# A change to a kernel

A Trainium2 kernel in Tile. Each change is traced through the code before it is run; then its result is given, and at the end why.

## The inputs

From the reference program:

~~~python
D_MODEL = 1024
BATCH = 1
SEQ = 512
DEPTH = 2
GRID_W = 64
CTX_LEN = 256
N_MIXERS = 2
NORM_EPS = 1e-6
FFN_HIDDEN = -(-8 * D_MODEL // (3 * 256)) * 256
LRU_WIDTH = D_MODEL
LRU_BLOCK = 256
LRU_BLOCKS = LRU_WIDTH // LRU_BLOCK
CONV_W = 4
CONV_LEFT = 1
RG_C = 8.0
MLA_HEADS = 8
Q_LORA = 384
KV_LORA = 256
QK_NOPE = 128
QK_ROPE = 64
V_HEAD = 128
SM_SCALE = (QK_NOPE + QK_ROPE) ** -0.5
Q_BLOCK = 128
ROPE_THETA = 10000.0
kernel_name = 'hybrid_rglru_mla_prefix_dit'
_drawn_inputs = setup_inputs
def setup_inputs(seed: int = 0) -> dict:
    key = jax.random.key(seed)
    ks = jax.random.split(key, 24)
    f32 = jnp.float32
    n_lru = (DEPTH + 1) // 2
    n_mla = DEPTH // 2
    r = LRU_WIDTH
    def nrm(k, shape, fan_in):
        return jax.random.normal(k, shape, f32) * fan_in ** -0.5
    def gain(k, shape):
        return 1.0 + 0.05 * jax.random.normal(k, shape, f32)
    a0 = jax.random.uniform(ks[14], (n_lru, 2, r), f32, 0.9, 0.999)
    s = a0 ** (1.0 / RG_C)
    lam = jnp.log(s) - jnp.log1p(-s)
    return {
        'x': jax.random.normal(ks[0], (BATCH, SEQ, D_MODEL), f32),
        'c': jax.random.normal(ks[1], (BATCH, D_MODEL), f32),
        'ctx': jax.random.normal(ks[2], (BATCH, CTX_LEN, D_MODEL), f32),
        'c_ctx': jax.random.normal(ks[3], (D_MODEL,), f32),
        'ada_w': nrm(ks[4], (DEPTH, D_MODEL, 6 * D_MODEL), D_MODEL),
        'ada_b': 0.01 * jax.random.normal(ks[5], (DEPTH, 6 * D_MODEL), f32),
        'norm_mix_g': gain(ks[6], (DEPTH, D_MODEL)),
        'norm_ffn_g': gain(ks[7], (DEPTH, D_MODEL)),
        'ffn_w_in': nrm(ks[8], (DEPTH, D_MODEL, 2 * FFN_HIDDEN), D_MODEL),
        'ffn_w_out': nrm(ks[9], (DEPTH, FFN_HIDDEN, D_MODEL), FFN_HIDDEN),
        'lru_w_in': nrm(ks[10], (n_lru, D_MODEL, 2 * r), D_MODEL),
        'lru_conv_w': nrm(ks[11], (n_lru, CONV_W, r), CONV_W),
        'lru_conv_b': 0.01 * jax.random.normal(ks[12], (n_lru, r), f32),
        'lru_gate_w': nrm(ks[13], (n_lru, 2, 2, LRU_BLOCKS, LRU_BLOCK, LRU_BLOCK), LRU_BLOCK),
        'lru_gate_b': 0.01 * jax.random.normal(ks[15], (n_lru, 2, 2, r), f32),
        'lru_lambda': lam,
        'lru_w_out': nrm(ks[16], (n_lru, r, D_MODEL), r),
        'mla_w_in': nrm(ks[17], (n_mla, D_MODEL, Q_LORA + KV_LORA + QK_ROPE), D_MODEL),
        'mla_q_norm_g': gain(ks[18], (n_mla, Q_LORA)),
        'mla_kv_norm_g': gain(ks[19], (n_mla, KV_LORA)),
        'mla_w_uq': nrm(ks[20], (n_mla, Q_LORA, MLA_HEADS * (QK_NOPE + QK_ROPE)), Q_LORA),
        'mla_w_ukv': nrm(ks[21], (n_mla, KV_LORA, MLA_HEADS * (QK_NOPE + V_HEAD)), KV_LORA),
        'mla_w_o': nrm(ks[22], (n_mla, MLA_HEADS * V_HEAD, D_MODEL), MLA_HEADS * V_HEAD),
        'final_norm_g': gain(ks[23], (D_MODEL,)),
    }
def setup_inputs(seed=0):
    import zlib
    import numpy as np
    out = dict(_drawn_inputs(seed))
    spreads = {}
    factors = {'norm_ffn_g': 2.865,
     'lru_conv_b': 2.921,
     'lru_gate_b': 8.0,
     'mla_q_norm_g': 8.0,
     'mla_kv_norm_g': 8.0}
    for name, (base, spread) in spreads.items():
        noise = np.random.default_rng([zlib.crc32(name.encode()), seed]).standard_normal(out[name].shape)
        drawn = base * np.exp(spread * noise) if base else spread * noise
        out[name] = jnp.asarray(drawn.astype(out[name].dtype))
    for name, factor in factors.items():
        out[name] = (out[name] * factor).astype(out[name].dtype)
    return out
~~~

## The kernel

This version passes the check below. Parts that the changes do not touch are left out, as marked.

~~~python
import math
from contextlib import ExitStack
import concourse.bass as bass
import concourse.tile as tile
from concourse import mybir
from concourse.masks import make_identity
from concourse._compat import with_exitstack
F32 = mybir.dt.float32
F32R = mybir.dt.float32r
AF = mybir.ActivationFunctionType
ALU = mybir.AluOpType
AX = mybir.AxisListType
P = 128
D = 1024
KT = D // P
SEQ = 512
CTX = 256
T = SEQ + CTX
NT = T // P
HID = 2816
EPS = 1e-6
HEADS = 8
NOPE = 128
ROPE = 64
SM_SCALE = (NOPE + ROPE) ** -0.5
LAT = slice(0, SEQ)
CTXS = slice(SEQ, T)
PARTS = (LAT, CTXS)
NB_W = 4
NB_RAW = 2
NB_ADA = 2
class Stream:
    def __init__(self, nc, raw_pool, w_pool):
        self.nc, self.raw_pool, self.w_pool = nc, raw_pool, w_pool
        self.loads, self.units = [], []
        self.loaded = self.split = self.base = 0
        self.raw, self.tiles, self.freed = {}, {}, set()
    def load(self, cols, emit):
        self.loads.append([cols, emit, 0])
        return len(self.loads) - 1
    def unit(self, load, n, pieces):
        self.units.append((load, n, pieces))
        self.loads[load][2] += 1
        return len(self.units) - 1
    def fill(self):
        while self.loaded < len(self.loads) and self.loaded < min(self.raw, default=self.loaded) + NB_RAW:
            cols, emit, _ = self.loads[self.loaded]
            t = self.raw_pool.tile([P, 2048], F32, name=f"raw{self.loaded}", tag="raw")
            emit(t)
            self.raw[self.loaded] = t
            self.loaded += 1
    def advance(self, limit=1 << 30):
        nc = self.nc
        while self.split < min(len(self.units), self.base + NB_W, limit):
            i = self.split
            load, n, pieces = self.units[i]
            raw = self.raw[load]
            hi = self.w_pool.tile([P, 1024], F32R, name=f"wh{i}", tag="wh")
            lo = self.w_pool.tile([P, 1024], F32R, name=f"wl{i}", tag="wl")
            for dst, src in pieces:
                nc.scalar.activation(dst(hi), src(raw), AF.Copy)
            for dst, src in pieces:
                nc.vector.tensor_tensor(dst(lo), src(raw), dst(hi).bitcast(F32), op=ALU.subtract)
            self.tiles[i] = (hi, lo)
            self.split += 1
            self.loads[load][2] -= 1
            if self.loads[load][2] == 0:
                del self.raw[load]
                self.fill()
    def get(self, i):
        return self.tiles[i]
    def done(self, i):
        self.freed.add(i)
        while self.base in self.freed:
            self.freed.discard(self.base)
            del self.tiles[self.base]
            self.base += 1
        self.advance()
HOOK = None
@with_exitstack
def kernel_body(ctx, tc, x, c, ctx_in, c_ctx, ada_w, ada_b, norm_mix_g, norm_ffn_g, ffn_w_in,
# ... lines 82 to 86 left out
    def hook(name, ap):
        if HOOK is not None:
            HOOK(nc, name, ap)
    const = ctx.enter_context(tc.tile_pool(name="const", bufs=1))
    raw_pool = ctx.enter_context(tc.tile_pool(name="raw", bufs=NB_RAW))
    w_pool = ctx.enter_context(tc.tile_pool(name="w", bufs=NB_W))
    big = ctx.enter_context(tc.tile_pool(name="big", bufs=1))
    tmp = ctx.enter_context(tc.tile_pool(name="tmp", bufs=2))
    hstack, adastack = ExitStack(), ExitStack()
    hpool = hstack.enter_context(tc.tile_pool(name="h0", bufs=1, side="right"))
    hh = hpool.tile([P, KT, T], F32R, name="hh0")
    hl = hpool.tile([P, KT, T], F32R, name="hl0")
    ada_pool = adastack.enter_context(tc.tile_pool(name="ada", bufs=NB_ADA, side="right"))
    psm = ctx.enter_context(tc.tile_pool(name="psm", bufs=3, space=bass.MemoryType.PSUM))
    psa = ctx.enter_context(tc.tile_pool(name="psa", bufs=1, space=bass.MemoryType.PSUM))
    psx = ctx.enter_context(tc.tile_pool(name="psx", bufs=1, space=bass.MemoryType.PSUM))
    def ps_main(name):
        return psm.tile([P, 1024], F32, name=name, tag="main")
    def ps_aux(name):
        return psx.tile([P, 512], F32, name=name, tag="aux")
    ident = const.tile([P, P], F32, name="ident")
    make_identity(nc, ident)
    ones = const.tile([P, P], F32, name="ones")
    nc.vector.memset(ones, 1.0)
    ctx.enter_context(tc.manual_schedule())
    rows_c = const.tile([16, P], F32, name="rows_c")
    rows_b = const.tile([P, P], F32, name="rows_b")
    rows_d = const.tile([101, P], F32, name="rows_d")
    nc.scalar.dma_start(rows_c[0:8, :], c.rearrange("o (k p) -> (o k) p", p=P))
    nc.scalar.dma_start(rows_c[8:16, :], c_ctx.rearrange("(k p) -> k p", p=P))
    xload = ExitStack()
    xpool = xload.enter_context(tc.tile_pool(name="xload", bufs=1))
    xtok = xpool.tile([P, NT, D], F32, name="xtok")
# ... lines 120 to 123 left out
    NQ, QK = 4, 2
    ada0_tiles = {}
    def ada0_load(q):
        for kq in range(KT // QK):
            t = xpool.tile([P, QK, 2, 256], F32, name=f"ada0_{q}_{kq}", tag="ada0", bufs=4)
            for ch in range(2):
                c0 = ch * D + q * 256
                nc.sync.dma_start(t[:, :, ch, :], ada_w[0, kq * QK * P:(kq + 1) * QK * P, c0:c0 + 256]
                                  .rearrange("(k p) n -> p k n", p=P))
            ada0_tiles[q, kq] = t
# ... lines 134 to 136 left out
    def ada_fill():
        while ada_state["loaded"] < len(adas) and ada_state["loaded"] < ada_state["used"] + NB_ADA:
            i = ada_state["loaded"]
            l, ch, k = adas[i]
            t = ada_pool.tile([P, 1024], F32, name=f"ada{i}", tag="ada")
            nc.scalar.dma_start(t, ada_w[l, k * P:(k + 1) * P, ch * D:(ch + 1) * D])
            ada_tiles[i] = t
            ada_state["loaded"] += 1
# ... lines 145 to 147 left out
    for lo_, hi_, src in (
        (0, 8, final_norm_g.rearrange("(r p) -> r p", p=P)),
        (8, 40, lru_conv_w.rearrange("o w (r p) -> (o w r) p", p=P)),
        (40, 48, lru_conv_b.rearrange("o (r p) -> (o r) p", p=P)),
        (48, 80, lru_gate_b.rearrange("o d g (r p) -> (o d g r) p", p=P)),
        (80, 96, lru_lambda.rearrange("o d (r p) -> (o d r) p", p=P)),
# ... lines 154 to 157 left out
    st = Stream(nc, raw_pool, w_pool)
    def flat(t):
        return t[:, :]
    def std_units(w, col0, ncols, row0=0, kt=KT, ucols=P):
        ln = st.load(kt * ncols, lambda t: nc.sync.dma_start(
            t[:, :kt * ncols].rearrange("p (k n) -> p k n", k=kt),
            w[row0:row0 + kt * P, col0:col0 + ncols].rearrange("(k p) n -> p k n", p=P)))
        ids = []
        for u in range(ncols // ucols):
            dst = lambda t: t[:, :kt * ucols].rearrange("p (k n) -> p k n", k=kt)
            src = lambda t, u=u: t[:, :kt * ncols].rearrange("p (k n) -> p k n", k=kt)[
                :, :, u * ucols:(u + 1) * ucols]
            ids.append(st.unit(ln, kt * ucols, [(dst, src)]))
        return ids
    u_units, gate_units = [None] * 4, [None] * 4
    g_units, lo_units = [[None] * 2 for _ in range(4)], [[None] * 2 for _ in range(4)]
    def lru_out_unit(n, half):
        return std_units(lru_w_out[0], half * 512, 512, row0=n * 256, kt=2, ucols=512)[0]
    def lru_gate_units(n):
        ids = []
        def emit(t):
            for d in range(2):
                for g in range(2):
                    nc.sync.dma_start(
                        t[:, (d * 2 + g) * 512:(d * 2 + g + 1) * 512].rearrange("p (k n) -> p k n", k=2),
                        lru_gate_w[0, d, g, n].rearrange("(k p) n -> p k n", p=P))
        ln = st.load(2048, emit)
        for d in range(2):
            ids.append(st.unit(ln, 1024, [(flat, lambda t, d=d: t[:, d * 1024:(d + 1) * 1024])]))
        return ids
    FILL = (
        ((("g", 0, 1),), (("g", 1, 0),), (("g", 1, 1),), (), ()),
        ((("o", 0, 0),), (("g", 2, 0),), (("o", 0, 1),), (("g", 2, 1),), ()),
        ((("o", 1, 0),), (("g", 3, 0),), (("o", 1, 1),), (), ()),
        ((("o", 2, 0),), (("g", 3, 1),), (), (("o", 2, 1),), ()),
    )
    def fill_units(f):
        kind, n, i = f
        if kind == "g":
            g_units[n][i], = std_units(lru_w_in[0], n * 256 + i * P, P)
        else:
            lo_units[n][i] = lru_out_unit(n, i)
    for n in range(4):
        u_units[n] = std_units(lru_w_in[0], D + n * 256, 256)
        if n == 0:
            fill_units(("g", 0, 0))
        for f in FILL[n][0]:
            fill_units(f)
        gate_units[n] = lru_gate_units(n)
        for fs in FILL[n][1:]:
            for f in fs:
                fill_units(f)
    for i in range(2):
        fill_units(("o", 3, i))
    HPH = (8, 8, 6)
    ffn_units = [[], []]
    def add_ffn(l):
        h0 = 0
        for nh in HPH:
            ins = []
            for j in range(0, nh, 2):
                gu = std_units(ffn_w_in[l], (h0 + j) * P, 256)
                uu = std_units(ffn_w_in[l], HID + (h0 + j) * P, 256)
                ins += [(gu[0], uu[0]), (gu[1], uu[1])]
            outs = []
            for m in range(0, KT, 2):
                outs += std_units(ffn_w_out[l], m * P, 256, row0=h0 * P, kt=nh)
            ffn_units[l].append((ins, outs))
            h0 += nh
    add_ffn(0)
    mla = {}
    def add_mla():
# ... lines 230 to 260 left out
        mla["wo"].append(wo_units(1))
    def wo_units(half):
        ids = []
        for q in range(2):
            ids += std_units(mla_w_o[0], q * 512, 512, row0=half * 512, kt=4, ucols=256)
        return ids
    add_mla()
    add_ffn(1)
    cols_b = const.tile([P, P], F32, name="cols_b")
    cols_d = const.tile([P, 101], F32, name="cols_d")
    csil = const.tile([P, KT, 32], F32, name="csil")
    dve.memset(csil, 0.0)
    srow = const.tile([16, P], F32, name="srow")
    act.activation(srow, rows_c, AF.Silu)
    pt = ps_aux("pt_c")
    pe.transpose(pt[:, :16], srow, ident[:16, :16])
    dve.tensor_copy(csil[:, :, 0], pt[:, 0:8])
    dve.tensor_copy(csil[:, :, 1], pt[:, 8:16])
    mod = const.tile([P, 2, 6, 2, KT], F32, name="mod")
    gm = const.tile([P, 4, 2, KT], F32, name="gm")
# ... lines 281 to 286 left out
    def ada0_step(q, kq):
        if kq == 0:
            ada_ps["q"] = psa.tile([P, 512], F32, name=f"psada0{q}", tag="ada")
        ps = ada_ps["q"]
        t = ada0_tiles.pop((q, kq)).rearrange("p k c n -> p k (c n)")
        for k2 in range(QK):
            k = kq * QK + k2
            for j in range(4):
                pe.matmul(ps[32 * j:32 * j + 32, :P], csil[:, k, :], t[:, k2, j * P:(j + 1) * P],
                          start=k == 0, stop=k == KT - 1)
    def ada0_evac(q):
        sb = tmp.tile([P, 256], F32, name=f"ada0sb{q}", tag="adasb", bufs=1)
        act.activation(sb[:, :P], ada_ps["q"][:, :P], AF.Copy)
        px = ps_aux(f"ada0x{q}")
        pe.transpose(px[:, :P], sb[:, :P], ident)
        pv = px[:, :P].rearrange("p (h j r) -> p h j r", h=2, j=2)
        for v in range(2):
            for ch in range(2):
                dve.tensor_tensor(mod[:, 0, ch, v, 2 * q:2 * q + 2], pv[:, ch, :, v],
                                  adab(0, ch)[:, 2 * q:2 * q + 2], op=ALU.add)
            dve.scalar_tensor_tensor(gm[:, 0, v, 2 * q:2 * q + 2], mod[:, 0, 1, v, 2 * q:2 * q + 2], 1.0,
                                     gcol(0)[:, 2 * q:2 * q + 2], op0=ALU.add, op1=ALU.mult)
# ... lines 309 to 311 left out
        i, l, ch, sb = ada_state["evac"]
# ... lines 313 to 320 left out
        if ch in (1, 4):
# ... lines 322 to 325 left out
    def ada_step(n=1):
        for _ in range(n):
            ada_evac()
            i = ada_state["used"]
            if i >= len(adas):
                return
            ada_fill()
            l, ch, k = adas[i]
            if k == 0:
                ada_ps[0] = psa.tile([P, 512], F32, name=f"psada{i}", tag="ada")
            ps = ada_ps[0]
            t = ada_tiles.pop(i)
            for j in range(4):
                pe.matmul(ps[32 * j:32 * j + 32, :256], csil[:, k, :], t[:, j * 256:(j + 1) * 256],
                          start=k == 0, stop=k == KT - 1)
            ada_state["used"] += 1
            if k == KT - 1:
                sb = tmp.tile([P, 256], F32, name=f"adasb{i}", tag="adasb", bufs=1)
                act.activation(sb, ps[:, :256], AF.Copy)
                ada_state["evac"] = (i, l, ch, sb)
    def ada_until(l, ch):
        n = (l * 6 + ch - 1) * KT - ada_state["used"]
        if n > 0:
            ada_step(n)
        if n >= 0:
            ada_evac()
    xT = big.tile([P, KT, T], F32, name="xT")
    ss6 = const.tile([P, NT], F32, name="ss6")
# ... lines 354 to 362 left out
    sp = const.tile([P, 16], F32, name="sp")
    lam = cols_d[:, 80:96]
    t1 = const.tile([P, 16], F32, name="t1")
    t2 = const.tile([P, 16], F32, name="t2")
    t3 = const.tile([P, 16], F32, name="t3")
# ... lines 368 to 375 left out
    for kk in (13, 11, 9, 7, 5, 3, 1):
# ... lines 377 to 381 left out
    m4 = const.tile([P, 16], F32, name="m4")
    p4 = const.tile([P, 16], F32, name="p4")
    m8 = const.tile([P, 16], F32, name="m8")
# ... lines 385 to 387 left out
    gbh = const.tile([P, 32], F32, name="gbh")
# ... lines 389 to 397 left out
    CTXG, LATG = (1, CTXS), (0, LAT)
    HALF0, HALF1 = (0, slice(0, 256)), (0, slice(256, SEQ))
    rst = const.tile([P, NT], F32, name="rst")
    acc = big.tile([P, T], F32, name="acc")
    def tiles_of(s):
        return range(s.start // P, s.stop // P)
    def rstd(ss, dst, n):
        dve.tensor_scalar(dst, ss, 1.0 / n, EPS, op0=ALU.mult, op1=ALU.add)
        act.activation(dst, dst, AF.Sqrt)
        dve.reciprocal(dst, dst)
    def col_rstd(sq, s, n, name):
        px = ps_aux(f"cst_{name}")
        r = tiles_of(s)
        for i, t in enumerate(r):
            pe.matmul(px[:, i:i + 1], sq[:, t * P:(t + 1) * P], ones[:, 0:1], start=True, stop=True)
        rstd(px[:, :len(r)], rst[:, r[0]:r[-1] + 1], n)
    def bcast(s, name, R, off):
        for i, t in enumerate(tiles_of(s)):
            dg = tmp.tile([P, P], F32, name=f"dg_{name}{t}", tag="dg")
            dve.tensor_scalar(dg, ident, rst[:, t:t + 1], None, op0=ALU.mult)
            pe.matmul(R[:, off + i * P:off + (i + 1) * P], ones, dg, start=True, stop=True)
    def norm_tile(k, w, l, ch, R, roff, group, hh, hl):
        v, s = group
        n = s.stop - s.start
        t = tmp.tile([P, T], F32, name=f"nt{w}_{k}_{s.start}", tag="nt")
        dve.scalar_tensor_tensor(t[:, :n], xT[:, k, s], gm[:, w, v, k:k + 1], R[:, roff:roff + n],
                                 op0=ALU.mult, op1=ALU.mult)
        act.activation(hh[:, k, s], t[:, :n], AF.Identity, bias=mod[:, l, ch, v, k:k + 1])
        dve.scalar_tensor_tensor(hl[:, k, s], t[:, :n], mod[:, l, ch, v, k:k + 1],
                                 hh[:, k, s].bitcast(F32), op0=ALU.add, op1=ALU.subtract)
    class Norm:
        def __init__(self, w, l, ch, group, hh, hl, name):
            self.a = (w, l, ch)
            self.group, self.h, self.name = group, (hh, hl), name
        def stats(self):
            col_rstd(acc, self.group[1], D, self.name)
        def spread(self):
            self.R = ps_aux(f"R_{self.name}")
            bcast(self.group[1], self.name, self.R, 0)
        def tiles(self, k0, k1):
            for k in range(k0, k1):
                norm_tile(k, *self.a, self.R, 0, self.group, *self.h)
    def boundary(last_group, na):
        n = len(last_group)
        i0, i1 = (0, 1) if n == 4 else (n // 4, n // 2)
        per = -(-KT // (n - i1 - 1)) if n - i1 > 1 else KT
        k = 0
        for i, f in enumerate(last_group):
            f()
            if i == i0:
                na.stats()
            if i == i1:
                na.spread()
            if i >= i1:
                na.tiles(k, min(KT, k + per))
                k = min(KT, k + per)
        na.tiles(k, KT)
    def entry(units, na, nb):
        hh, hl = na.h
        def mm(j, k, g):
            u, ps, off, _ = units[j]
            wh, wl = st.get(u)
            mm3(ps, wk(wh, k), wk(wl, k), hh[:, k], hl[:, k], [g[1]], k == 0, k == KT - 1, off)
        ja = [j for j in range(len(units)) if units[j][3]]
        for n, j in enumerate(ja):
# ... lines 463 to 466 left out
            if n == 1:
                nb.spread()
        for k in range(KT):
            nb.tiles(k, k + 1)
            for j in range(len(units)):
                mm(j, k, nb.group)
    def residual(m, ps, l, ch, group, stat):
        v, s = group
        dve.scalar_tensor_tensor(xT[:, m, s], ps[:, s], mod[:, l, ch, v, m:m + 1], xT[:, m, s],
                                 op0=ALU.mult, op1=ALU.add)
        if stat:
            if m == 0:
                act.activation(acc[:, s], xT[:, m, s], AF.Square)
            else:
                sq = tmp.tile([P, T], F32, name=f"sq{l}{ch}{m}{s.start}", tag="nt")
                act.activation(sq[:, s], xT[:, m, s], AF.Square)
                dve.tensor_tensor(acc[:, s], acc[:, s], sq[:, s], op=ALU.add)
    def mm3(ps, wh, wl, xh, xl, parts, first, last, off=0):
        for i, (a, b) in enumerate(((wh, xh), (wh, xl), (wl, xh))):
            for s in parts:
                pe.matmul(ps[:, off + s.start:off + s.stop], a, b[:, s],
                          start=first and i == 0, stop=last and i == 2)
    def wk(t, k, n=P):
        return t[:, k * n:(k + 1) * n]
    def prod(ps, unit, xh, xl, parts, kt=KT, off=0):
        wh, wl = st.get(unit)
        for k in range(kt):
            mm3(ps, wk(wh, k), wk(wl, k), xh[:, k], xl[:, k], parts, k == 0, k == kt - 1, off)
    SL = [LAT, CTXS]
# ... lines 496 to 498 left out
    Rs = acc
# ... lines 500 to 502 left out
    NKQ = KT // QK
    def first_mm(k, i):
        wh, wl = st.get(first3[i])
        mm3(p0[i], wk(wh, k), wk(wl, k), hh[:, k], hl[:, k], SL, k == 0, k == KT - 1)
# ... lines 507 to 511 left out
    for q in range(NQ):
        for k in (2 * q, 2 * q + 1):
            for g in (LATG, CTXG):
                norm_tile(k, 0, 0, 0, Rs, g[1].start, g, hh, hl)
# ... lines 516 to 532 left out
    lp = lru.enter_context(tc.tile_pool(name="lru", bufs=1))
    lt = lambda nm, tag, bufs, dt=F32, sh=T: lp.tile([P, sh] if isinstance(sh, int) else sh, dt,
                                                     name=nm, tag=tag, bufs=bufs)
    def conv(k, ps, uh, ul, kk):
        y = lt(f"yc{k}", "yc", 2)
        act.activation(y, ps[:, :T], AF.Identity, scale=convw(1, k), bias=convb(k))
        for a, b in ((0, SEQ), (SEQ, T)):
            for tap, o in ((0, -1), (2, 1), (3, 2)):
                s0, s1 = max(a, a - o), min(b, b - o)
                dve.scalar_tensor_tensor(y[:, s0:s1], ps[:, s0 + o:s1 + o], convw(tap, k), y[:, s0:s1],
                                         op0=ALU.mult, op1=ALU.add)
        act.activation(uh[:, kk, :], y, AF.Copy)
        dve.tensor_tensor(ul[:, kk, :], y, uh[:, kk, :].bitcast(F32), op=ALU.subtract)
        return y
    def lru_out(n, m, mt, group, stat=False):
        wh, wl = st.get(lo_units[n][m // 4])
        ps = ps_main(f"lo{n}_{m}")
        groups = (LATG, CTXG) if group is None else (group,)
        for k in range(2):
            o = k * 512 + (m % 4) * P
            mm3(ps, wh[:, o:o + P], wl[:, o:o + P], mt[0][:, k], mt[1][:, k],
                [g[1] for g in groups], k == 0, k == 1)
        for g in groups:
            residual(m, ps, 0, 2, g, stat)
    def gates(n, d, kk, uh, ul, yc):
        wh, wl = st.get(gate_units[n][d])
        tt = []
        for g in range(2):
            ps = ps_main(f"ga{n}{d}{kk}{g}")
            for k in range(2):
                o = (g * 2 + k) * 256 + kk * P
                mm3(ps, wh[:, o:o + P], wl[:, o:o + P], uh[:, k], ul[:, k], SL, k == 0, k == 1)
            th = lt(f"tg{n}{d}{kk}{g}", f"tg{g}", 2 - g)
            gi = (d * 2 + g) * 8 + 2 * n + kk
            act.activation(th, ps[:, :T], AF.Tanh, scale=0.5, bias=gbh[:, gi:gi + 1])
            tt.append(th)
        tr, ti = tt
        ci = d * 8 + 2 * n + kk
        cs = slice(ci, ci + 1)
        a = tmp.tile([P, T], F32, name=f"a{n}{d}{kk}", tag="nt")
        b = lt(f"b{n}{d}{kk}", "b", 3)
        act.activation(a, tr, AF.Exp, scale=m4[:, cs], bias=m4[:, cs])
        act.activation(b, tr, AF.Exp, scale=m8[:, cs], bias=m8[:, cs])
        act.activation(tr, tr, AF.Tanh, scale=p4[:, cs], bias=p4[:, cs])
        dve.scalar_tensor_tensor(b, b, 1.0, tr, op0=ALU.add, op1=ALU.mult)
        act.activation(b, b, AF.Sqrt, scale=0.25)
        dve.scalar_tensor_tensor(ti, ti, 1.0, yc[kk], op0=ALU.add, op1=ALU.mult)
        dve.tensor_tensor(b, b, ti, op=ALU.mult)
        if d == 0:
            dve.tensor_tensor_scan(b[:, CTXS], a[:, CTXS], b[:, CTXS], 0.0, op0=ALU.mult, op1=ALU.add)
            dve.tensor_tensor_scan(b[:, LAT], a[:, LAT], b[:, LAT], b[:, T - 1:T],
                                   op0=ALU.mult, op1=ALU.add)
        else:
            dve.tensor_tensor_scan(b[:, ::-1], a[:, ::-1], b[:, ::-1], 0.0, op0=ALU.mult, op1=ALU.add)
        return b
    gel = {}
    def gelu_of(n, kk, ps):
        ge = lt(f"gel{n}_{kk}", "gel", 4)
        act.activation(ge, ps[:, :T], AF.Gelu_apprx_tanh)
        gel[n, kk] = ge
        st.done(g_units[n][kk])
        ada_step()
    def g_unit(n, kk):
        ps = ps_main(f"g{n}_{kk}")
        prod(ps, g_units[n][kk], hh, hl, SL)
        gelu_of(n, kk, ps)
    def out_unit(n, half, mt):
        ada_until(0, 2)
        for m in range(half * 4, half * 4 + 4):
            lru_out(n, m, mt, None)
        st.done(lo_units[n][half])
        ada_step()
    prev = None
    for n in range(4):
        uh = lt(f"uh{n}", "uh", 1, F32R, [P, 2, T])
        ul = lt(f"ul{n}", "ul", 1, F32R, [P, 2, T])
        yc = []
        for kk in range(2):
# ... lines 611 to 617 left out
            if n:
                ada_step()
        fill = FILL[n]
        if n == 0:
            gelu_of(0, 0, p0[2])
        for f in fill[0]:
            g_unit(*f[1:]) if f[0] == "g" else out_unit(*f[1:], prev)
        fwd = {}
        for i, (d, kk) in enumerate(((0, 0), (0, 1), (1, 0), (1, 1))):
            b = gates(n, d, kk, uh, ul, yc)
            if d == 0:
                fwd[kk] = b
            else:
                dve.tensor_tensor(fwd[kk], fwd[kk], b, op=ALU.add)
                dve.tensor_tensor(gel[n, kk], fwd[kk], gel[n, kk], op=ALU.mult)
            if kk == 1:
                st.done(gate_units[n][d])
            for f in fill[1 + i]:
                g_unit(*f[1:]) if f[0] == "g" else out_unit(*f[1:], prev)
# ... lines 637 to 640 left out
        for kk in range(2):
            act.activation(mt[0][:, kk, :], gel[n, kk], AF.Copy)
            dve.tensor_tensor(mt[1][:, kk, :], gel[n, kk], mt[0][:, kk, :].bitcast(F32), op=ALU.subtract)
        prev = mt
# ... lines 645 to 648 left out
    nb = Norm(2, 0, 3, LATG, hh, hl, "f0b")
    def last_lru(m):
        lru_out(3, m, mt, LATG, True)
        if m % 4 == 3:
            st.done(lo_units[3][m // 4])
# ... lines 654 to 656 left out
    def ffn(l, na, nb, nxt):
# ... lines 658 to 660 left out
        hh, hl = na.h
        with ExitStack() as es:
            fp = es.enter_context(tc.tile_pool(name=f"ffn{l}", bufs=1))
            def pair_ps(nm):
                if l == 0:
                    return ps_main(nm + "g"), ps_main(nm + "u"), 0
                t = ps_main(nm)
                return t, t, SEQ
            for ph, (ins, outs) in enumerate(ffn_units[l]):
                nh = len(ins)
                ah = fp.tile([P, 8, T], F32R, name=f"ah{l}{ph}", tag="ah")
                al = fp.tile([P, 8, T], F32R, name=f"al{l}{ph}", tag="al")
# ... lines 673 to 689 left out
                for j, (gu, uu) in enumerate(ins):
# ... lines 691 to 699 left out
                    sg = fp.tile([P, T], F32, name=f"sg{l}{ph}{j}", tag="sg", bufs=2)
# ... lines 701 to 709 left out
                lastp = ph == len(ffn_units[l]) - 1
                def out_tile(m, groups, done):
                    ps = ps_main(f"fo{l}{ph}{m}")
                    prod(ps, outs[m], ah, al, [g[1] for g in groups], kt=nh)
                    for g in groups:
                        residual(m, ps, l, 5, g, lastp)
                    if done:
                        st.done(outs[m])
                        ada_step()
# ... lines 719 to 732 left out
    def mla_mix():
        es = ExitStack()
        mp = es.enter_context(tc.tile_pool(name="mla", bufs=1))
        cosb = mp.tile([P, SEQ], F32, name="cosb")
        sinb = mp.tile([P, SEQ], F32, name="sinb")
        nc.scalar.dma_start(cosb, rope_cos)
        nc.scalar.dma_start(sinb, rope_sin)
        kvh = mp.tile([P, 2, T], F32R, name="kvh")
        kvl = mp.tile([P, 2, T], F32R, name="kvl")
        cqh = mp.tile([P, 3, SEQ], F32R, name="cqh")
        cql = mp.tile([P, 3, SEQ], F32R, name="cql")
        ka = mp.tile([P, T], F32R, name="ka")
        kb = mp.tile([P, T], F32R, name="kb")
        es1 = ExitStack()
        m1 = es1.enter_context(tc.tile_pool(name="mla1", bufs=1))
        ckv = m1.tile([P, 2, T], F32, name="ckv")
        cq = m1.tile([P, 3, SEQ], F32, name="cq")
        akv = m1.tile([P, T], F32, name="akv")
        aq = m1.tile([P, SEQ], F32, name="aq")
        def evac_sq(dst, ps, n, accd, first):
            act.activation(dst, ps[:, :n], AF.Copy)
            if first:
                act.activation(accd, ps[:, :n], AF.Square)
            else:
                sq = tmp.tile([P, T], F32, name=f"sqm{n}", tag="nt")
                act.activation(sq[:, :n], ps[:, :n], AF.Square)
                dve.tensor_tensor(accd, accd, sq[:, :n], op=ALU.add)
        def norm_lat(src, accd, dh, dl, kt, n, g0, name, Rp):
            for k in range(kt):
                t = tmp.tile([P, T], F32, name=f"nl{name}{k}", tag="nt")
                dve.scalar_tensor_tensor(t[:, :n], src[:, k, :], cols_d[:, g0 + k:g0 + k + 1], Rp[:, :n],
                                         op0=ALU.mult, op1=ALU.mult)
                act.activation(dh[:, k, :], t[:, :n], AF.Copy)
                dve.tensor_tensor(dl[:, k, :], t[:, :n], dh[:, k, :].bitcast(F32), op=ALU.subtract)
# ... lines 767 to 774 left out
        def rope(xs, sh):
            dve.stream_shuffle(sh, xs, swap)
            dve.tensor_tensor(sh, sh, sinb, op=ALU.mult)
            dve.tensor_tensor(xs, xs, cosb, op=ALU.mult)
            dve.tensor_tensor(xs, xs, sh, op=ALU.add)
        def cq_unit(k):
            ps = ps_main(f"cq{k}")
            prod(ps, mla["cq"][k], hh, hl, [LAT])
            evac_sq(cq[:, k, :], ps, SEQ, aq, False)
            st.done(mla["cq"][k])
# ... lines 785 to 800 left out
        kro = m1.tile([P, T], F32, name="kro")
        ksh = m1.tile([P, SEQ], F32, name="ksh")
# ... lines 803 to 810 left out
        op = es.enter_context(tc.tile_pool(name="headout", bufs=1))
        es2 = ExitStack()
        hp = es2.enter_context(tc.tile_pool(name="heads", bufs=1))
# ... lines 814 to 817 left out
        def v_part(p, g):
# ... lines 819 to 821 left out
            vt[p, g] = [hp.tile([P, len(tiles), 256], F32R, name=f"v{s}{p}{g}", tag=f"v{s}{g}",
# ... lines 823 to 833 left out
        def split_ps(dh, dl, ps):
            act.activation(dh, ps, AF.Copy)
            dve.tensor_tensor(dl, ps, dh.bitcast(F32), op=ALU.subtract)
        def k_part(h):
            p, i = divmod(h, 2)
            wh, wl = st.get(mla["ukv"][p])
            ps = ps_main(f"k{h}")
            for k in range(2):
                o = k * 512 + i * 256
                mm3(ps, wh[:, o:o + P], wl[:, o:o + P], kvh[:, k], kvl[:, k], SL, k == 0, k == 1)
            kt_[h] = (hp.tile([P, T], F32R, name=f"kh{h}", tag="kh", bufs=2),
                      hp.tile([P, T], F32R, name=f"kl{h}", tag="kl", bufs=2))
            split_ps(*kt_[h], ps[:, :T])
            if i == 1:
                st.done(mla["ukv"][p])
        def q_part(h):
            p, i = divmod(h, 2)
            wh, wl = st.get(mla["uqn"][p])
            ps = ps_main(f"q{h}")
            for k in range(3):
                o = k * 256 + i * P
                mm3(ps, wh[:, o:o + P], wl[:, o:o + P], cqh[:, k], cql[:, k], [LAT], k == 0, k == 2)
            qt[h] = (hp.tile([P, SEQ], F32R, name=f"qh{h}", tag="qh", bufs=2),
                     hp.tile([P, SEQ], F32R, name=f"ql{h}", tag="ql", bufs=2))
            split_ps(*qt[h], ps[:, :SEQ])
            if i == 1:
                st.done(mla["uqn"][p])
        qr = {}
        def qr_part(p):
# ... lines 863 to 867 left out
            xs = tmp.tile([P, T], F32, name=f"qx{p}", tag="nt")
            sh = tmp.tile([P, T], F32, name=f"qs{p}", tag="nt")
            act.activation(xs[:, :SEQ], ps[:, :SEQ], AF.Copy)
            rope(xs[:, :SEQ], sh[:, :SEQ])
            for i in range(2):
                h = 2 * p + i
                r = slice(64 * i, 64 * i + 64)
                q = hp.tile([P, SEQ], F32R, name=f"qa{h}", tag="qa", bufs=3)
# ... lines 876 to 880 left out
        KC = ((0, 384, 0), (384, 768, 512))
        small = const.tile([P, 3, 8], F32, name="small")
        def scores(h, qb, i):
# ... lines 884 to 894 left out
            pr = hp.tile([P, 2, 384], F32, name=f"p{h}{qb}", tag="pr", bufs=2)
# ... lines 896 to 902 left out
        def trans(h, qb, pr):
            if qb % 2 == 0:
                pth[0] = (hp.tile([P, NT, 256], F32R, name=f"pth{h}{qb}", tag="pth", bufs=1),
                          hp.tile([P, NT, 256], F32R, name=f"ptl{h}{qb}", tag="ptl", bufs=1))
            ph_, pl_ = pth[0]
            ps = ps_main(f"t{h}{qb}")
            for kb_ in range(NT):
                pe.transpose(ps[:, kb_ * P:(kb_ + 1) * P],
                             pr[:, kb_ // 3, (kb_ % 3) * P:(kb_ % 3 + 1) * P], ident)
            o = (qb % 2) * P
            pv = ps[:, :T].rearrange("p (t n) -> p t n", n=P)
            split_ps(ph_[:, :, o:o + P], pl_[:, :, o:o + P], pv)
        def pv_part(h, half, px):
# ... lines 916 to 924 left out
            if half == 0:
                ot[h] = (op.tile([P, SEQ], F32R, name=f"oh{h}", tag="oh", bufs=4),
                         op.tile([P, SEQ], F32R, name=f"ol{h}", tag="ol", bufs=4))
            qs = slice(half * 256, half * 256 + 256)
            split_ps(ot[h][0][:, qs], ot[h][1][:, qs], ps[:, :256])
        def wo_tile(half, m, groups, done):
            u = mla["wo"][half][m // 2]
            wh, wl = st.get(u)
            ps = ps_main(f"wo{half}{m}")
            for k in range(4):
                o = k * 256 + (m % 2) * P
                oh, ol = ot[half * 4 + k]
                mm3(ps, wh[:, o:o + P], wl[:, o:o + P], oh, ol, [g[1] for g in groups], k == 0, k == 3)
            for g in groups:
                residual(m, ps, 1, 2, g, half == 1)
            if done and m % 2:
                st.done(u)
# ... lines 942 to 984 left out
        hpool = ctx.enter_context(tc.tile_pool(name="h1", bufs=1, side="right"))
        na2.h = nb2.h = (hpool.tile([P, KT, SEQ], F32R, name="hh1"), hpool.tile([P, KT, SEQ], F32R, name="hl1"))
# ... lines 987 to 991 left out
    class Final:
        def __init__(self, group, name):
            self.s, self.name = group[1], name
        def stats(self):
            col_rstd(acc, self.s, D, self.name)
            for k in range(KT):
                dve.tensor_scalar(xT[:, k, self.s], xT[:, k, self.s], fin_g[:, k:k + 1], None, op0=ALU.mult)
        def spread(self):
            for t in tiles_of(self.s):
                ps = ps_main(f"fin{t}")
                for k in range(KT):
                    pe.transpose(ps[:, k * P:(k + 1) * P], xT[:, k, t * P:(t + 1) * P], ident)
                o = raw_pool.tile([P, 2048], F32, name=f"fo{t}", tag="raw")[:, :D]
                act.activation(o, ps, AF.Copy, scale=rst[:, t:t + 1])
                nc.sync.dma_start(out[0, t * P:(t + 1) * P, :], o)
        def tiles(self, k0, k1):
            pass
    fa, fb = Final(HALF0, "fina"), Final(HALF1, "finb")
# ... lines 1010 to 1012 left out
_INS = ["x", "c", "ctx", "c_ctx", "ada_w", "ada_b", "norm_mix_g", "norm_ffn_g", "ffn_w_in", "ffn_w_out",
        "lru_w_in", "lru_conv_w", "lru_conv_b", "lru_gate_w", "lru_gate_b", "lru_lambda", "lru_w_out",
        "mla_w_in", "mla_q_norm_g", "mla_kv_norm_g", "mla_w_uq", "mla_w_ukv", "mla_w_o", "final_norm_g"]
_OUTS = [((1, 512, 1024), "float32")]
def _rope_tables():
    import numpy as np
    f = np.float32
    inv = (f(1.0) / (f(10000.0) ** (np.arange(0, 32, 2, dtype=f) / f(32)))).astype(f)
    tok = np.arange(SEQ)
    ang = [np.outer(inv, pos.astype(f)).astype(f) for pos in (tok // 64, tok % 64)]
    cos = np.concatenate([np.cos(a) for a in (ang[0], ang[0], ang[1], ang[1])]).astype(f)
    sin = np.concatenate([-np.sin(ang[0]), np.sin(ang[0]), -np.sin(ang[1]), np.sin(ang[1])]).astype(f)
    return (np.ascontiguousarray(np.concatenate([cos, cos])),
            np.ascontiguousarray(np.concatenate([sin, sin])))
def kernel(**inputs):
# ... lines 1028 to 1036 left out
    for name, a in given.items():
        arrays[f"in_{name}_dram"] = a
        args.append(nc.dram_tensor(f"in_{name}_dram", a.shape, _mybir.dt.from_np(a.dtype), kind="ExternalInput").ap())
    for i, (shape, dtype) in enumerate(_OUTS):
        dt = _mybir.dt.from_np(_np.dtype(dtype))
        args.append(nc.dram_tensor(f"out_{i}_dram", shape, dt, kind="ExternalOutput").ap())
# ... lines 1043 to 1047 left out
~~~

## The check

Each version is built for the chip and then run in the instruction-level simulator with its race detector on. The run must end, and the outputs must be finite and agree with the reference within bounds. A version can fail by a data race, a semaphore race, a deadlock, NaN or inf, wrong values, a read of memory that it has not written, or a refusal by the build. The simulator fills memory that was never written with NaN and refuses most reads of bytes that still belong to an earlier tile. Tile gives a tile its slot at its first write; tiles of one tag take their slots in the order in which the code first writes them, while other ready work may be reordered; a deadlock over slots is found when the kernel is built.

## Change 1, to the kernel above

~~~diff
--- before.py
+++ after.py
@@ -34,7 +34,7 @@
         self.nc, self.raw_pool, self.w_pool = nc, raw_pool, w_pool
         self.loads, self.units = [], []
         self.loaded = self.split = self.base = 0
-        self.raw, self.tiles, self.freed = {}, {}, set()
+        self.raw, self.tiles, self.freed, self.pending = {}, {}, set(), []
     def load(self, cols, emit):
         self.loads.append([cols, emit, 0])
         return len(self.loads) - 1
@@ -51,6 +51,7 @@
             self.loaded += 1
     def advance(self, limit=1 << 30):
         nc = self.nc
+        self.flush()
         while self.split < min(len(self.units), self.base + NB_W, limit):
             i = self.split
             load, n, pieces = self.units[i]
@@ -59,15 +60,26 @@
             lo = self.w_pool.tile([P, 1024], F32R, name=f"wl{i}", tag="wl")
             for dst, src in pieces:
                 nc.scalar.activation(dst(hi), src(raw), AF.Copy)
-            for dst, src in pieces:
-                nc.vector.tensor_tensor(dst(lo), src(raw), dst(hi).bitcast(F32), op=ALU.subtract)
             self.tiles[i] = (hi, lo)
             self.split += 1
-            self.loads[load][2] -= 1
-            if self.loads[load][2] == 0:
-                del self.raw[load]
-                self.fill()
+            self.pending.append(i)
+            if len(self.pending) > 1:
+                self._low(self.pending.pop(0))
+    def _low(self, i):
+        load, n, pieces = self.units[i]
+        raw, (hi, lo) = self.raw[load], self.tiles[i]
+        for dst, src in pieces:
+            self.nc.vector.tensor_tensor(dst(lo), src(raw), dst(hi).bitcast(F32), op=ALU.subtract)
+        self.loads[load][2] -= 1
+        if self.loads[load][2] == 0:
+            del self.raw[load]
+            self.fill()
+    def flush(self):
+        while self.pending:
+            self._low(self.pending.pop(0))
     def get(self, i):
+        if i in self.pending:
+            self.flush()
         return self.tiles[i]
     def done(self, i):
         self.freed.add(i)
@@ -109,13 +121,13 @@
     ones = const.tile([P, P], F32, name="ones")
     nc.vector.memset(ones, 1.0)
     ctx.enter_context(tc.manual_schedule())
-    rows_c = const.tile([16, P], F32, name="rows_c")
-    rows_b = const.tile([P, P], F32, name="rows_b")
-    rows_d = const.tile([101, P], F32, name="rows_d")
+    xload = ExitStack()
+    xpool = xload.enter_context(tc.tile_pool(name="xload", bufs=1))
+    rows_c = xpool.tile([16, P], F32, name="rows_c")
+    rows_b = xpool.tile([P, P], F32, name="rows_b")
+    rows_d = xpool.tile([101, P], F32, name="rows_d")
     nc.scalar.dma_start(rows_c[0:8, :], c.rearrange("o (k p) -> (o k) p", p=P))
     nc.scalar.dma_start(rows_c[8:16, :], c_ctx.rearrange("(k p) -> k p", p=P))
-    xload = ExitStack()
-    xpool = xload.enter_context(tc.tile_pool(name="xload", bufs=1))
     xtok = xpool.tile([P, NT, D], F32, name="xtok")
     for t in range(4):
         nc.sync.dma_start(xtok[:, t, :], x[0, t * P:(t + 1) * P, :])
@@ -185,30 +197,33 @@
         for d in range(2):
             ids.append(st.unit(ln, 1024, [(flat, lambda t, d=d: t[:, d * 1024:(d + 1) * 1024])]))
         return ids
-    FILL = (
-        ((("g", 0, 1),), (("g", 1, 0),), (("g", 1, 1),), (), ()),
-        ((("o", 0, 0),), (("g", 2, 0),), (("o", 0, 1),), (("g", 2, 1),), ()),
-        ((("o", 1, 0),), (("g", 3, 0),), (("o", 1, 1),), (), ()),
-        ((("o", 2, 0),), (("g", 3, 1),), (), (("o", 2, 1),), ()),
+    def o2(n, half):
+        return [("o", n, half, 0), ("o", n, half, 1)]
+    STEPS = (
+        [("g", 0, 1), (1, 0, 0), (2, 0, 0), ("g", 1, 0), (3, 0, 0), (1, 0, 1), (2, 0, 1), ("g", 1, 1),
+         (3, 0, 1), (1, 1, 0), (2, 1, 0), (1, 1, 1), (3, 1, 0), (2, 1, 1), (3, 1, 1)],
+        o2(0, 0) + [(1, 0, 0), (2, 0, 0), ("g", 2, 0), (3, 0, 0), (1, 0, 1), ("o", 0, 1, 0), (2, 0, 1),
+                    ("o", 0, 1, 1), (3, 0, 1), (1, 1, 0), (2, 1, 0), ("g", 2, 1), (3, 1, 0), (1, 1, 1),
+                    (2, 1, 1), (3, 1, 1)],
+        o2(1, 0) + [(1, 0, 0), (2, 0, 0), ("g", 3, 0), (3, 0, 0), (1, 0, 1), ("o", 1, 1, 0), (2, 0, 1),
+                    ("o", 1, 1, 1), (3, 0, 1), (1, 1, 0), (2, 1, 0), (3, 1, 0), (1, 1, 1),
+                    (2, 1, 1), (3, 1, 1)],
+        o2(2, 0) + [(1, 0, 0), (2, 0, 0), ("g", 3, 1), (3, 0, 0), (1, 0, 1), ("o", 2, 1, 0), (2, 0, 1),
+                    (3, 0, 1), (1, 1, 0), (2, 1, 0), (1, 1, 1), ("o", 2, 1, 1), (3, 1, 0),
+                    (2, 1, 1), (3, 1, 1)],
     )
-    def fill_units(f):
-        kind, n, i = f
-        if kind == "g":
-            g_units[n][i], = std_units(lru_w_in[0], n * 256 + i * P, P)
-        else:
-            lo_units[n][i] = lru_out_unit(n, i)
     for n in range(4):
         u_units[n] = std_units(lru_w_in[0], D + n * 256, 256)
         if n == 0:
-            fill_units(("g", 0, 0))
-        for f in FILL[n][0]:
-            fill_units(f)
-        gate_units[n] = lru_gate_units(n)
-        for fs in FILL[n][1:]:
-            for f in fs:
-                fill_units(f)
-    for i in range(2):
-        fill_units(("o", 3, i))
+            g_units[0][0], = std_units(lru_w_in[0], 0, P)
+        for f in STEPS[n]:
+            if f[0] == "g":
+                g_units[f[1]][f[2]], = std_units(lru_w_in[0], f[1] * 256 + f[2] * P, P)
+            elif f[0] == "o" and f[3] == 0:
+                lo_units[f[1]][f[2]] = lru_out_unit(f[1], f[2])
+            elif f == (1, 0, 0):
+                gate_units[n] = lru_gate_units(n)
+    lo_units[3] = [lru_out_unit(3, i) for i in range(2)]
     HPH = (8, 8, 6)
     ffn_units = [[], []]
     def add_ffn(l):
@@ -270,7 +285,7 @@
     cols_d = const.tile([P, 101], F32, name="cols_d")
     csil = const.tile([P, KT, 32], F32, name="csil")
     dve.memset(csil, 0.0)
-    srow = const.tile([16, P], F32, name="srow")
+    srow = xpool.tile([16, P], F32, name="srow")
     act.activation(srow, rows_c, AF.Silu)
     pt = ps_aux("pt_c")
     pe.transpose(pt[:, :16], srow, ident[:16, :16])
@@ -423,20 +438,28 @@
         dve.scalar_tensor_tensor(t[:, :n], xT[:, k, s], gm[:, w, v, k:k + 1], R[:, roff:roff + n],
                                  op0=ALU.mult, op1=ALU.mult)
         act.activation(hh[:, k, s], t[:, :n], AF.Identity, bias=mod[:, l, ch, v, k:k + 1])
-        dve.scalar_tensor_tensor(hl[:, k, s], t[:, :n], mod[:, l, ch, v, k:k + 1],
-                                 hh[:, k, s].bitcast(F32), op0=ALU.add, op1=ALU.subtract)
+        return lambda: dve.scalar_tensor_tensor(
+            hl[:, k, s], t[:, :n], mod[:, l, ch, v, k:k + 1], hh[:, k, s].bitcast(F32),
+            op0=ALU.add, op1=ALU.subtract)
     class Norm:
         def __init__(self, w, l, ch, group, hh, hl, name):
             self.a = (w, l, ch)
             self.group, self.h, self.name = group, (hh, hl), name
         def stats(self):
+            flush_acc()
             col_rstd(acc, self.group[1], D, self.name)
         def spread(self):
             self.R = ps_aux(f"R_{self.name}")
             bcast(self.group[1], self.name, self.R, 0)
         def tiles(self, k0, k1):
+            low = None
             for k in range(k0, k1):
-                norm_tile(k, *self.a, self.R, 0, self.group, *self.h)
+                nxt = norm_tile(k, *self.a, self.R, 0, self.group, *self.h)
+                if low:
+                    low()
+                low = nxt
+            if low:
+                low()
     def boundary(last_group, na):
         n = len(last_group)
         i0, i1 = (0, 1) if n == 4 else (n // 4, n // 2)
@@ -449,6 +472,7 @@
             if i == i1:
                 na.spread()
             if i >= i1:
+                flush_acc()
                 na.tiles(k, min(KT, k + per))
                 k = min(KT, k + per)
         na.tiles(k, KT)
@@ -466,21 +490,30 @@
                 nb.stats()
             if n == 1:
                 nb.spread()
-        for k in range(KT):
-            nb.tiles(k, k + 1)
-            for j in range(len(units)):
-                mm(j, k, nb.group)
+        low = [None] * KT
+        for k in range(KT + 1):
+            if k < KT:
+                low[k] = norm_tile(k, *nb.a, nb.R, 0, nb.group, hh, hl)
+            if k:
+                low[k - 1]()
+                for j in range(len(units)):
+                    mm(j, k - 1, nb.group)
+    accs = []
+    def flush_acc():
+        while accs:
+            accs.pop(0)()
     def residual(m, ps, l, ch, group, stat):
         v, s = group
         dve.scalar_tensor_tensor(xT[:, m, s], ps[:, s], mod[:, l, ch, v, m:m + 1], xT[:, m, s],
                                  op0=ALU.mult, op1=ALU.add)
+        flush_acc()
         if stat:
             if m == 0:
                 act.activation(acc[:, s], xT[:, m, s], AF.Square)
             else:
                 sq = tmp.tile([P, T], F32, name=f"sq{l}{ch}{m}{s.start}", tag="nt")
                 act.activation(sq[:, s], xT[:, m, s], AF.Square)
-                dve.tensor_tensor(acc[:, s], acc[:, s], sq[:, s], op=ALU.add)
+                accs.append(lambda: dve.tensor_tensor(acc[:, s], acc[:, s], sq[:, s], op=ALU.add))
     def mm3(ps, wh, wl, xh, xl, parts, first, last, off=0):
         for i, (a, b) in enumerate(((wh, xh), (wh, xl), (wl, xh))):
             for s in parts:
@@ -511,8 +544,9 @@
     st.advance(3)
     for q in range(NQ):
         for k in (2 * q, 2 * q + 1):
-            for g in (LATG, CTXG):
-                norm_tile(k, 0, 0, 0, Rs, g[1].start, g, hh, hl)
+            lows = [norm_tile(k, 0, 0, 0, Rs, g[1].start, g, hh, hl) for g in (LATG, CTXG)]
+            for low in lows:
+                low()
         for i in range(3):
             first_mm(2 * q, i)
         if q + 2 < NQ:
@@ -554,29 +588,37 @@
                 [g[1] for g in groups], k == 0, k == 1)
         for g in groups:
             residual(m, ps, 0, 2, g, stat)
-    def gates(n, d, kk, uh, ul, yc):
+    gs = {}
+    def gates1(n, d, kk, uh, ul):
         wh, wl = st.get(gate_units[n][d])
-        tt = []
+        gs["t", d, kk] = tt = []
         for g in range(2):
             ps = ps_main(f"ga{n}{d}{kk}{g}")
             for k in range(2):
                 o = (g * 2 + k) * 256 + kk * P
                 mm3(ps, wh[:, o:o + P], wl[:, o:o + P], uh[:, k], ul[:, k], SL, k == 0, k == 1)
-            th = lt(f"tg{n}{d}{kk}{g}", f"tg{g}", 2 - g)
+            th = lt(f"tg{n}{d}{kk}{g}", f"tg{g}", 2)
             gi = (d * 2 + g) * 8 + 2 * n + kk
             act.activation(th, ps[:, :T], AF.Tanh, scale=0.5, bias=gbh[:, gi:gi + 1])
             tt.append(th)
-        tr, ti = tt
+        if kk == 1:
+            st.done(gate_units[n][d])
+    def gates2(n, d, kk, y):
+        tr, ti = gs["t", d, kk]
         ci = d * 8 + 2 * n + kk
         cs = slice(ci, ci + 1)
         a = tmp.tile([P, T], F32, name=f"a{n}{d}{kk}", tag="nt")
         b = lt(f"b{n}{d}{kk}", "b", 3)
+        gs["ab", d, kk] = (a, b)
+        act.activation(b, tr, AF.Exp, scale=m8[:, cs], bias=m8[:, cs])
         act.activation(a, tr, AF.Exp, scale=m4[:, cs], bias=m4[:, cs])
-        act.activation(b, tr, AF.Exp, scale=m8[:, cs], bias=m8[:, cs])
         act.activation(tr, tr, AF.Tanh, scale=p4[:, cs], bias=p4[:, cs])
+        dve.scalar_tensor_tensor(ti, ti, 1.0, y, op0=ALU.add, op1=ALU.mult)
         dve.scalar_tensor_tensor(b, b, 1.0, tr, op0=ALU.add, op1=ALU.mult)
+    def gates3(n, d, kk):
+        a, b = gs["ab", d, kk]
+        ti = gs["t", d, kk][1]
         act.activation(b, b, AF.Sqrt, scale=0.25)
-        dve.scalar_tensor_tensor(ti, ti, 1.0, yc[kk], op0=ALU.add, op1=ALU.mult)
         dve.tensor_tensor(b, b, ti, op=ALU.mult)
         if d == 0:
             dve.tensor_tensor_scan(b[:, CTXS], a[:, CTXS], b[:, CTXS], 0.0, op0=ALU.mult, op1=ALU.add)
@@ -584,7 +626,9 @@
                                    op0=ALU.mult, op1=ALU.add)
         else:
             dve.tensor_tensor_scan(b[:, ::-1], a[:, ::-1], b[:, ::-1], 0.0, op0=ALU.mult, op1=ALU.add)
-        return b
+            f = gs["ab", 0, kk][1]
+            dve.tensor_tensor(f, f, b, op=ALU.add)
+            dve.tensor_tensor(gel[n, kk], f, gel[n, kk], op=ALU.mult)
     gel = {}
     def gelu_of(n, kk, ps):
         ge = lt(f"gel{n}_{kk}", "gel", 4)
@@ -596,12 +640,13 @@
         ps = ps_main(f"g{n}_{kk}")
         prod(ps, g_units[n][kk], hh, hl, SL)
         gelu_of(n, kk, ps)
-    def out_unit(n, half, mt):
+    def out_part(n, half, part, mt):
         ada_until(0, 2)
-        for m in range(half * 4, half * 4 + 4):
+        for m in range(half * 4 + part * 2, half * 4 + part * 2 + 2):
             lru_out(n, m, mt, None)
-        st.done(lo_units[n][half])
-        ada_step()
+        if part == 1:
+            st.done(lo_units[n][half])
+            ada_step()
     prev = None
     for n in range(4):
         uh = lt(f"uh{n}", "uh", 1, F32R, [P, 2, T])
@@ -617,23 +662,19 @@
             st.done(u_units[n][kk])
             if n:
                 ada_step()
-        fill = FILL[n]
         if n == 0:
             gelu_of(0, 0, p0[2])
-        for f in fill[0]:
-            g_unit(*f[1:]) if f[0] == "g" else out_unit(*f[1:], prev)
-        fwd = {}
-        for i, (d, kk) in enumerate(((0, 0), (0, 1), (1, 0), (1, 1))):
-            b = gates(n, d, kk, uh, ul, yc)
-            if d == 0:
-                fwd[kk] = b
+        for f in STEPS[n]:
+            if f[0] == "g":
+                g_unit(*f[1:])
+            elif f[0] == "o":
+                out_part(*f[1:], prev)
+            elif f[0] == 1:
+                gates1(n, *f[1:], uh, ul)
+            elif f[0] == 2:
+                gates2(n, *f[1:], yc[f[2]])
             else:
-                dve.tensor_tensor(fwd[kk], fwd[kk], b, op=ALU.add)
-                dve.tensor_tensor(gel[n, kk], fwd[kk], gel[n, kk], op=ALU.mult)
-            if kk == 1:
-                st.done(gate_units[n][d])
-            for f in fill[1 + i]:
-                g_unit(*f[1:]) if f[0] == "g" else out_unit(*f[1:], prev)
+                gates3(n, *f[1:])
         if n < 3:
             mt = (lt(f"mh{n}", "mh", 1, F32R, [P, 2, T]), lt(f"ml{n}", "ml", 1, F32R, [P, 2, T]))
         else:
@@ -993,6 +1034,7 @@
         def __init__(self, group, name):
             self.s, self.name = group[1], name
         def stats(self):
+            flush_acc()
             col_rstd(acc, self.s, D, self.name)
             for k in range(KT):
                 dve.tensor_scalar(xT[:, k, self.s], xT[:, k, self.s], fin_g[:, k:k + 1], None, op0=ALU.mult)
~~~

### Trace

1. Hunks in order.
- `Stream`: the lo subtract, the load countdown and `fill()` move to `_low`, one unit late; `flush` in `advance` and `get`. Tags "raw" (2 slots), "wh"/"wl" (4).
- `rows_c`, `rows_b`, `rows_d`, `srow` move from `const` to `xpool`.
- `FILL` becomes `STEPS`.
- `norm_tile` returns the `hl` write as a lambda; `Norm.tiles`, `entry` and the first loop call it late. Tag "nt" (pool `tmp`, 2 slots).
- `residual` defers the `acc` add; `flush_acc` is called in `residual`, `boundary` and both `stats`.
- `gates` splits into three; "tg1" goes from 1 to 2 slots; "nt" tile `a` and "b" (3 slots) live across steps.
- `out_unit` becomes `out_part`; the LRU loop walks `STEPS`.

2. Stream: is `self.raw[load]` always present? After the pop, pending holds only the unit just split. Units 0 and 1 share load 0 (u0); unit 2 is load 1 (g00), unit 3 load 2 (g01). In `advance(3)`: split 0; split 1, low 0; split 2, low 1, load 0 deleted, `fill` loads 2. Pending is [2], flushed by `get(first3[2])` or by the next `advance`.
Consecutive single-unit loads L, L+1, L+2 in one call: split L; split L+1, low L, fill brings L+2; split L+2 finds it. At the split of unit i, all units up to i-2 are lowered, so the minimum raw key is at least load(i-1) and load(i) is within `NB_RAW`. A raw slot is taken only after `del self.raw[load]`, which follows its last reader.

3. Can a unit be read or freed before its lo is written? Every `get` flushes if `i in self.pending`, and `done` follows a `get`. The output tiles of tag "raw" in `Final.spread` need all raw tiles read; the last unit is fetched by `get` before then, which flushes it.

4. Window `base + NB_W`, n=0. Units: u 0,1; g00 2; g01 3; gate 4,5; g10 6; g11 7. After conv and `gelu_of(0, 0)` base=3, split to 7. g01 done: base 4, split to 8. g10 (6) is freed, (1,0,1) frees 4, g11 frees 7, (1,1,1) frees 5, base 8.
n=1: u 8,9; o00 10; gate 11,12; g20 13; o01 14; g21 15. After u, base 10. o00 part 1 done: base 11, split to 15, so 13 and 14 exist. (1,0,1) frees 11: base 12, split to 16, so ("g",2,1) finds 15. (1,1,1) frees 12, base 16.
n=2: u 16,17; o 18; gate 19,20; g30 21; o11 22: same pattern, base ends at 23. n=3: u 23,24; o 25; gate 26,27; g31 28; o21 29; then 30,31. Unit 29 is used with base 27, inside the window; after (1,1,1) base is 29 and part 1 frees it. No `get` falls outside.

5. "nt" slots in the LRU. n=0 writes a00 (read until (3,0,0)), a01, a10, a11. a11 is written at (2,1,1) after (3,1,0); at most two are live. `lru_out(n, m, mt, None)` has `stat=False`, so out parts between steps 2 and 3 take no "nt" tile. Splitting weights uses other tags.

6. "tg0"/"tg1", two slots each. In n=0 and n=3, (1,1,1) precedes (3,1,0): t11 takes the slot of t01, whose last read is in (3,0,1), already issued. ti10 stays in the other slot. (1,1,0) needs t00's slot, freed at (3,0,0). With one slot for "tg1", (1,1,1) would block ScalarE ahead of the Sqrt; the change to `2` closes that.

7. "b", three slots: b00, b01, b10 live, b11 written at (2,1,1). It needs a slot freed in (3,1,0), where b10 and, as `f`, b00 have their last reads. All four lists place (3,1,0) before (2,1,1), so the ScalarE write waits on VectorE work whose ScalarE input, the Sqrt of b10, was issued earlier.

8. "gel", four slots. n=0 writes g00, g01, g10, g11. g20 in n=1 needs g00's slot, released by the `mt` copy at the end of n=0. g21 takes g01's. g30 (n=2) and g31 (n=3) take slots of n=1's pair. `gel[3, 1]` is written at the fifth step of n=3, before (3,1,1) reads it.

9. "mh"/"ml", one slot: `prev` is read by out parts of block n-1, all inside `STEPS[n]`, before the new `mt` is written. m runs 0,1 / 2,3 / 4,5 / 6,7, and `done` comes after part 1.

10. Gate arithmetic. Both Exp reads of `tr` precede `act.activation(tr, tr, AF.Tanh, ...)`; `ti` becomes (ti+1)*y with `yc[f[2]]`, where f = (2, d, kk) gives kk. `b` passes add-mult, Sqrt, times `ti`, scan as before. The backward step adds into `gs["ab", 0, kk][1]`, scanned earlier in the same n. The operand forms are those of the old instructions, all SBUF from partition 0.

11. Deferred `hl` writes. In `tiles`: t0, t1, low0, t2 (slot of t0, read by low0 before), low1. Two slots suffice provided no `sq` is pending. `boundary` flushes before `na.tiles` in the loop, and the trailing `na.tiles(k, KT)` follows the last flush. In `entry`, `nb.stats()` flushes before the loop; `mm(j, k - 1, ...)` follows `low[k - 1]()`, and k = 8 only drains. The first loop holds two tiles and runs both lows before `first_mm`.

12. Deferred `acc` add. The lambda captures `s` and `sq` per call. At most one `sq` is pending, since `residual` flushes before allocating the next. At m == 0 the flush precedes the Square into `acc`. Both readers via `col_rstd(acc, ...)` flush first. A deadlock would need two further "nt" tiles before a flush. After a boundary nothing is pending, as i = n-1 ≥ i1 flushes. Groups run before a boundary are flushed by the boundary's first `residual`. The MLA tail and the last `ffn` lines are left out; the printed callers show no such gap.

13. `xpool` lifetime. The readers of `rows_b` and `rows_d` (transposes into `cols_b`, `cols_d`) and the close of `xload` are left out. `cols_d` is read at `lam = cols_d[:, 80:96]`, near `ss6`, while `xpool` still serves `ada0_load` in the later q loop; `srow` is read at once by the transpose.

14. Space. "tg1" gains 768×4 = 3072 bytes per partition in `lru`. Four 128-column fp32 tiles leave `const`: 4×512 = 2048 bytes, now held only during `xload`. Net growth in the LRU phase is 1024 bytes; the total cannot be formed from the printed lines. PSUM tags and counts are unchanged.

15. Forecast. No certain fault was found. The riskiest new access is the write of b11 into a slot freed in (3,1,0), closed by (3,1,0) standing before (2,1,1) in every `STEPS` row; next is the pending `sq` in "nt", closed by `flush_acc()` in `boundary` and `stats`. Residual risks are the 1024 extra bytes of SBUF and an "nt" deadlock in unprinted lines. The version is expected to pass.

Verdict before the run: it passes the check (chance of passing: 80 in 100).

### Result

The version passed the check.

## Why change 1 passed

A near version deadlocked:

~~~text
DeadlockException: Deadlock detected!
Tile nt2_1_512_3028 (needed by I-3029, InstTensorScalarPtr from kernel.py::438) is waiting for a slot of tag 'nt' of pool 'tmp' (bufs=2); all of that tag's slots are held by nt2_0_512_3025, sq0240_3016.
Tile raw27_3307 (needed by I-3308, InstDMACopy from kernel.py::174) is waiting for a slot of tag 'raw' of pool 'raw' (bufs=2); all of that tag's slots are held by raw25_2782, raw26_3002.
Tile f000_3100 (needed by I-3103, InstMatmult from kernel.py::519) is waiting for a slot of tag 'main' of pool 'psm' (bufs=3); all of that tag's slots are held by lo3_5_3037, lo3_6_3060, lo3_7_3079.
[cut]
~~~

From that version to this one:

~~~diff
--- before.py
+++ after.py
@@ -473,4 +473,5 @@
                 na.spread()
             if i >= i1:
+                flush_acc()
                 na.tiles(k, min(KT, k + per))
                 k = min(KT, k + per)
~~~

The tightest place is tag "nt" in pool `tmp` (`bufs=2`), where two deferred reads meet. `residual` leaves `sq` unread until the next `flush_acc()`. `Norm.tiles` writes tile k+1 before `low()` reads tile k, so it needs both slots.

The rule comes from the code and the message: a slot is held until its tile's last access, here a read, and where an engine keeps the written order, a write that needs the slot cannot stand ahead of that read on the same engine. The Trainium skill, "PSUM — Partial Sum Buffer", states that the VectorE queue is strict FIFO. `tc.manual_schedule()` likely keeps the written order.

The message fits `boundary` over `last_lru` (call left out, likely n = 8, so i1 = 4 and per = 3):
- `sq0240` is l 0, ch 2, m 4, start 0, with its add pending.
- `na.tiles(0, 3)` writes `nt2_0_512` into the second slot.
- I-3029 needs a third slot for `nt2_1_512`, while `low()` of tile 0 and the add come later on VectorE.
- The waits on "raw" and "main" likely follow from that stall.

In the hunk shown, `flush_acc()` before `na.tiles(k, min(KT, k + per))` issues the add first and frees the slot of `sq`. In the kernel before the change, both reads directly followed their writes. The near version's deadlock is found at build and gives no program.

On a chip. No chip run of this version is shown, and a pass in the simulator leaves that open.

The trace in hindsight. Step 11 decided it: "Two slots suffice provided no `sq` is pending", closed by the flush in `boundary`. Step 12 gave a necessary condition that the near version met, two further "nt" tiles before a flush; the deadlock also needs the second to be written before the last read of the first, as in `Norm.tiles`. Step 15 put the b11 slot first, while the near version's run points to the `sq` slot that it put second. The pass settles the doubts on the 1024 extra bytes, on "nt" in unprinted lines and on the `xpool` lifetime. Resting on left-out lines: step 2 (`add_mla` loads), 3 (final calls), 9 (`mt` at n = 3), 11 (head of `entry`), 12 (`ffn` and MLA tails), 13 and 14 (close of `xload`).

To carry over. When a change defers the last read of a pooled tile, count the live tiles of that tag at each later first write, across all functions that share the tag. Check that the deferred read is issued before any write on the same engine that needs its slot.
